# A change to a kernel

A Trainium2 kernel in Tile. Each change is traced through the code before it is run; then its result is given, and at the end why.

## The inputs

From the reference program:

~~~python
D_MODEL = 1024
BATCH = 1
SEQ = 1024
DEPTH = 2
N_META = 16
D_RNN = D_MODEL
LRU_HEADS = 16
LRU_HEAD_DIM = D_RNN // LRU_HEADS
CONV_A = 4
LRU_C = 8.0
D_CONV = D_MODEL
CONV_B = 3
N_GROUPS = 4
EXPERTS_PER_GROUP = 8
N_EXPERTS = N_GROUPS * EXPERTS_PER_GROUP
TOP_K = 2
D_EXPERT = D_MODEL // 2
BLK = 128
N_MIXERS = 2
N_A_LAYERS = (DEPTH + 1) // 2
N_B_LAYERS = DEPTH // 2
ALPHA = (2.0 * DEPTH) ** 0.25
BETA = (8.0 * DEPTH) ** -0.25
LN_EPS = 1e-5
kernel_name = "hybrid_rglru_shortconv_hmoe_deepnorm"
_drawn_inputs = setup_inputs
def setup_inputs(seed: int = 0) -> dict:
    key = jax.random.key(seed)
    ks = jax.random.split(key, 24)
    def nrm(k, shape, scale):
        return jax.random.normal(k, shape, jnp.float32) * scale
    u = jax.random.uniform(ks[10], (N_A_LAYERS, D_RNN), jnp.float32, 0.9, 0.999)
    a0 = u ** (1.0 / LRU_C)
    lru_lambda = jnp.log(a0) - jnp.log1p(-a0)
    return {
        "x": nrm(ks[0], (BATCH, SEQ, D_MODEL), 1.0),
        "meta_tokens": nrm(ks[1], (N_META, D_MODEL), 1.0),
        "lru_w_in": nrm(ks[2], (N_A_LAYERS, D_MODEL, 2 * D_RNN), D_MODEL ** -0.5),
        "lru_conv_w": nrm(ks[3], (N_A_LAYERS, CONV_A, D_RNN), CONV_A ** -0.5),
        "lru_conv_b": nrm(ks[4], (N_A_LAYERS, D_RNN), 0.01),
        "lru_w_a": nrm(ks[5], (N_A_LAYERS, LRU_HEADS, LRU_HEAD_DIM, LRU_HEAD_DIM), LRU_HEAD_DIM ** -0.5),
        "lru_b_a": nrm(ks[6], (N_A_LAYERS, D_RNN), 0.01),
        "lru_w_i": nrm(ks[7], (N_A_LAYERS, LRU_HEADS, LRU_HEAD_DIM, LRU_HEAD_DIM), LRU_HEAD_DIM ** -0.5),
        "lru_b_i": nrm(ks[8], (N_A_LAYERS, D_RNN), 0.01),
        "lru_lambda": lru_lambda,
        "lru_w_out": nrm(ks[9], (N_A_LAYERS, D_RNN, D_MODEL), BETA * D_RNN ** -0.5),
        "sc_w_in": nrm(ks[11], (N_B_LAYERS, D_MODEL, 3 * D_CONV), D_MODEL ** -0.5),
        "sc_conv_w": nrm(ks[12], (N_B_LAYERS, CONV_B, D_CONV), CONV_B ** -0.5),
        "sc_w_out": nrm(ks[13], (N_B_LAYERS, D_CONV, D_MODEL), BETA * D_CONV ** -0.5),
        "moe_w_group": nrm(ks[14], (DEPTH, D_MODEL, N_GROUPS), D_MODEL ** -0.5),
        "moe_b_group": nrm(ks[15], (DEPTH, N_GROUPS), 0.01),
        "moe_w_expert": nrm(ks[16], (DEPTH, D_MODEL, N_EXPERTS), D_MODEL ** -0.5),
        "moe_b_expert": nrm(ks[17], (DEPTH, N_GROUPS, EXPERTS_PER_GROUP), 0.01),
        "moe_w_gate": nrm(ks[18], (DEPTH, N_EXPERTS, D_MODEL, D_EXPERT), D_MODEL ** -0.5),
        "moe_w_up": nrm(ks[19], (DEPTH, N_EXPERTS, D_MODEL, D_EXPERT), D_MODEL ** -0.5),
        "moe_w_down": nrm(ks[20], (DEPTH, N_EXPERTS, D_EXPERT, D_MODEL), BETA * D_EXPERT ** -0.5),
        "ln_g": 1.0 + nrm(ks[21], (DEPTH, 2, D_MODEL), 0.02),
        "ln_b": nrm(ks[22], (DEPTH, 2, D_MODEL), 0.02),
    }
def setup_inputs(seed=0):
    import zlib
    import numpy as np
    out = dict(_drawn_inputs(seed))
    spreads = {}
    factors = {'meta_tokens': 2.791,
     'lru_conv_b': 3.072,
     'lru_b_a': 49.766,
     'lru_b_i': 52.925,
     'moe_b_group': 29.095,
     'moe_b_expert': 8.0}
    for name, (base, spread) in spreads.items():
        noise = np.random.default_rng([zlib.crc32(name.encode()), seed]).standard_normal(out[name].shape)
        drawn = base * np.exp(spread * noise) if base else spread * noise
        out[name] = __import__('jax').numpy.asarray(drawn.astype(out[name].dtype))
    for name, factor in factors.items():
        out[name] = (out[name] * factor).astype(out[name].dtype)
    return out
~~~

## The kernel

This version passes the check below. Parts that the changes do not touch are left out, as marked.

~~~python
import math
from contextlib import ExitStack
import concourse.bass as bass
import concourse.tile as tile
from concourse import mybir
from concourse.bass import ds
from concourse.masks import make_identity
from concourse._compat import with_exitstack
F32 = mybir.dt.float32
F32R = mybir.dt.float32r
BF = mybir.dt.bfloat16
I32 = mybir.dt.int32
AF = mybir.ActivationFunctionType
OP = mybir.AluOpType
AX = mybir.AxisListType
D = 1024
S = 1024
NM = 16
T = S + NM
KD = D // 128
NG = 4
NE = 32
F = 512
KF = F // 128
SLOT = 128
ALPHA = math.sqrt(2.0)
EPS = 1e-5
PAGE = 1040
NPAGES = 45
BIG = 1 << 20
META = 8
BLOCKS = [[[META, 0, 1], [2], [3], [4], [5], [6], [7]], [[0, 1, 2], [3], [4], [5], [6], [7]]]
ROUTES = [[[META, 0, 1], [2, 3], [4, 5], [6, 7]], [[0, 1, 2], [3, 4, 5], [6, 7]]]
START = 5
SKEW = 3
LAG = 3
STEP = (4, 0)
AH0 = [[META, 0, 1, 2, 3], [4, 5]]
AH1 = [range(8), []]
RESIDUALS = [(META, 0, 1), (0, 1, 2, 3)]
PAIRS = [(META, 0, 1), range(8)]
DIRECT = (6, 7)
G0 = math.sqrt(2.0 / math.pi)
G1 = G0 * 0.044715
@with_exitstack
def hybrid(ctx, tc, x, meta_tokens, lru_w_in, lru_conv_w, lru_conv_b, lru_w_a, lru_b_a, lru_w_i, lru_b_i,
           lru_lambda, lru_w_out, sc_w_in, sc_conv_w, sc_w_out, moe_w_group, moe_b_group, moe_w_expert,
           moe_b_expert, moe_w_gate, moe_w_up, moe_w_down, ln_g, ln_b, out, dbg=None, cap=SLOT, stop=None):
    nc = tc.nc
    dbg = dbg or {}
    NLV = -(-(S + 2) // SLOT) if cap == SLOT else -(-(S + 2 - cap) // SLOT) + 1
    NCOL = NLV * NE
    NOV = (2 * (S + 2)) // SLOT if cap == SLOT else 64
    cst = ctx.enter_context(tc.tile_pool(name="cst", bufs=1))
    pgs = ctx.enter_context(tc.tile_pool(name="pgs", bufs=1))
    sml = ctx.enter_context(tc.tile_pool(name="sml", bufs=2))
    psp = ctx.enter_context(tc.tile_pool(name="psp", bufs=1, space=bass.MemoryType.PSUM))
    drm = ctx.enter_context(tc.tile_pool(name="drm", bufs=1, space=bass.MemoryType.DRAM))
    ctx.enter_context(tc.manual_schedule())
    V, A, P, PE, SP = nc.vector, nc.scalar, nc.gpsimd, nc.tensor, nc.sync
    A_LIVE, B_LIVE, OUT_LIVE = NPAGES - 15, NPAGES - 9, NPAGES - 10
    live = [0]
    spacer = cst.tile([1, 1], F32, name="spacer")
    def page(dt=F32, name="pg"):
        live[0] += 1
        assert live[0] <= NPAGES, f"{live[0]} pages at {name}"
        return pgs.tile([128, PAGE], dt, name=name, tag="pg", bufs=NPAGES)
    def free(*ts):
        live[0] -= len(ts)
    def bank(name="bk"):
        return psp.tile([128, 512], F32, name=name, tag="bk", bufs=8)
    def f(ap):
        return ap.bitcast(F32)
    def split(src, hi, lo, eng=V):
        A.activation(hi, src, AF.Copy)
        eng.tensor_tensor(lo, src, f(hi), op=OP.subtract)
    def dump(name, ap):
        if name in dbg:
            SP.dma_start(dbg[name], ap)
    items = []
    def item(src, shape):
        items.append(dict(src=src, shape=shape))
        return len(items) - 1
    def wcol(w, c0, n):
        return w[:, c0:c0 + n].rearrange("(k p) n -> p k n", p=128)
    def wrow(w, r0, nk):
        return w[r0:r0 + 128 * nk, :].rearrange("(k p) n -> p k n", p=128)
    u2_it, u1_it, sc_it = {}, {}, {}
    gate_it, up_it, down_it = {}, {}, {}
    for c in range(KD):
        u2_it[c] = item(wcol(lru_w_in[0], D + 128 * c, 128), (KD, 128))
        u1_it[c] = item(wcol(lru_w_in[0], 128 * c, 128), (KD, 128))
    wo_it = [item(wrow(lru_w_out[0], 128 * c, 1), (1, D)) for c in range(KD)]
    def moe_items(l):
        for e in range(NE + 1):
            if e < NE:
                gate_it[l, e] = [item(wrow(moe_w_gate[l, e], 256 * j, 2), (2, F)) for j in range(4)]
            if e > 0:
                down_it[l, e - 1] = [item(wrow(moe_w_down[l, e - 1], 128 * j, 1), (1, D)) for j in range(4)]
            if e < NE:
                up_it[l, e] = [item(wrow(moe_w_up[l, e], 256 * j, 2), (2, F)) for j in range(4)]
    moe_items(0)
    for c in range(KD):
        sc_it[c] = [item(wcol(sc_w_in[0], q * D + 128 * c, 128), (KD, 128)) for q in (2, 1, 0)]
    so_it = [item(wrow(sc_w_out[0], 128 * c, 1), (1, D)) for c in range(KD)]
    moe_items(1)
    n_loaded = [0]
    n_split = [0]
    def load_next():
        it = items[n_loaded[0]]
        k, n = it["shape"]
        it["raw"] = page(name="wraw")
        it["v"] = lambda t: t[:, :k * n].rearrange("p (k n) -> p k n", k=k)
        SP.dma_start(it["v"](it["raw"]), it["src"])
        n_loaded[0] += 1
    def split_next(eng):
        if n_loaded[0] == n_split[0]:
            load_next()
        it = items[n_split[0]]
        it["hi"], it["lo"] = page(F32R, "whi"), page(F32R, "wlo")
        w = it["shape"][0] * it["shape"][1]
        split(it["raw"][:, :w], it["hi"][:, :w], it["lo"][:, :w], eng)
        free(it["raw"])
        it["h"], it["l"] = it["v"](it["hi"]), it["v"](it["lo"])
        n_split[0] += 1
    limit = [wo_it[-1] + 1]
    def pump(maxlive):
        while live[0] < maxlive and n_loaded[0] < limit[0]:
            load_next()
    def need(i, ahead=1, eng=V):
        while n_split[0] <= min(i + ahead, limit[0] - 1):
            split_next(eng)
        return items[i]
    def drop(i):
        free(items[i]["hi"], items[i]["lo"])
    ident = cst.tile([128, 128], F32, name="ident")
    make_identity(nc, ident)
    alpha = cst.tile([128, 128], F32, name="alpha")
    V.tensor_scalar(alpha, ident, ALPHA, None, op0=OP.mult)
    xt = {}
    def load_x(j):
        xt[j] = page(name="xt")
        if j == 8:
            SP.dma_start(xt[j][:NM, :D], meta_tokens)
        else:
            SP.dma_start(xt[j][:, :D], x[0, 128 * j:128 * j + 128, :])
    for j in (8, 0, 1):
        load_x(j)
    load_next()
    load_next()
    for j in range(2, 8):
        load_x(j)
    par_pg = page(name="par_r")
    par_r = par_pg[:104, :128]
    par_r2 = par_pg[:32, 128:256]
    for r0, src in ((0, lru_conv_w[0].rearrange("t (c p) -> (t c) p", p=128)),
                    (32, lru_conv_b[0].rearrange("(c p) -> c p", p=128)),
                    (40, lru_b_a[0].rearrange("(c p) -> c p", p=128)),
                    (48, lru_b_i[0].rearrange("(c p) -> c p", p=128)),
                    (56, lru_lambda[0].rearrange("(c p) -> c p", p=128)),
                    (64, sc_conv_w[0].rearrange("t (c p) -> (t c) p", p=128)),
                    (88, ln_g[0, 1].rearrange("(c p) -> c p", p=128)),
                    (96, ln_b[0, 1].rearrange("(c p) -> c p", p=128))):
        P.dma_start(par_r[r0:r0 + src.shape[0]], src)
    for w, src in enumerate((ln_g, ln_b)):
        for l in range(2):
            r0 = 16 * w + 8 * l
            P.dma_start(par_r2[r0:r0 + 8], src[l, 0].rearrange("(c p) -> c p", p=128))
    par = cst.tile([128, 136], F32, name="par")
    hb2 = cst.tile([128, 2, KD], F32, name="hb2")
    ecst = cst.tile([128, KD], F32, name="ecst")
    V.memset(ecst, math.e)
    mhalf = cst.tile([128, 1], F32, name="mhalf")
    V.memset(mhalf, -0.5)
    gw, gw_raw = {}, []
    recs, wr, rbias, tabs, hdr, ysd = [], [], [], [], [], []
    h2d = drm.tile([S, D], F32, name="h2d")
    iota32, iota32b, onef, vmask, pcol, lcol, thr = (cst.tile([128, n], F32, name=nm) for nm, n in
                                   (("iota32", NE), ("iota32b", NE), ("onef", NE), ("vmask", 1), ("pcol", 1), ("lcol", 1),
                                    ("thr", 16)))
    tri, ones = (cst.tile([128, 128], BF, name=nm) for nm in ("tri", "ones"))
    xg = [cst.tile([128, D], F32, name=f"xg{i}") for i in range(2)]
    wsum = [cst.tile([128, NG + NE], F32, name=f"ws{l}") for l in range(2)]
    jpg = []
    def load_gates():
        for nm, w in (("a", lru_w_a), ("i", lru_w_i)):
            t = page(name="gwraw")
            P.memset(t[:, :D], 0.0)
            tv = t[:, :D].rearrange("p (c n) -> p c n", c=KD)
            for s in range(2):
                P.dma_start(tv[64 * s:64 * s + 64, :, 64 * s:64 * s + 64],
                            w[0].rearrange("(c s) d e -> s d c e", s=2)[s])
            gw_raw.append(t)
    def small_constants():
        P.iota(iota32, pattern=[[1, NE]], base=0, channel_multiplier=0, allow_small_or_imprecise_dtypes=True)
        jpg.append(page(name="jp"))
        jp = jpg[0][:, :128]
        P.iota(jp, pattern=[[1, 128]], base=0, channel_multiplier=-1, allow_small_or_imprecise_dtypes=True)
        V.memset(ones, 1.0)
        P.iota(thr, pattern=[[SLOT, 16]], base=cap, channel_multiplier=0, allow_small_or_imprecise_dtypes=True)
        for l in range(2):
            rows = S + (2 if l == 0 else 0)
            r = cst.tile([128, 9, 2, 4], F32, name=f"rec{l}")
            V.memset(r, 0.0)
            ri = r.bitcast(I32)
            for w, st in ((0, 0), (1, rows)):
                if l == 0:
                    P.iota(ri[:, 0:1, :, w], pattern=[[0, 1], [st, 2]], base=S, channel_multiplier=1)
                o = 1 - l
                P.iota(ri[:, o:o + 8, :, w], pattern=[[128, 8], [st, 2]], base=0, channel_multiplier=1)
            recs.append(r)
            w = cst.tile([128, KD, NG + NE], F32, name=f"wr{l}")
            P.dma_start(w[:, :, :NG], moe_w_group[l].rearrange("(k p) n -> p k n", p=128))
            P.dma_start(w[:, :, NG:], moe_w_expert[l].rearrange("(k p) n -> p k n", p=128))
            wr.append(w)
            b = cst.tile([128, NG + NE], F32, name=f"rb{l}")
            bg, be = moe_b_group[l], moe_b_expert[l]
            P.dma_start(b[:, :NG], bass.AP(tensor=bg.tensor, offset=bg.offset, ap=[[0, 128], [1, NG]]))
            P.dma_start(b[:, NG:], bass.AP(tensor=be.tensor, offset=be.offset, ap=[[0, 128], [1, NE]]))
            rbias.append(b)
            tabs.append(drm.tile([SLOT * NCOL, 4], F32, name=f"tab{l}"))
            hdr.append(drm.tile([rows, D], F32, name=f"hd{l}"))
            ysd.append(drm.tile([2 * rows, D], F32, name=f"ys{l}"))
# ... lines 224 to 233 left out
    def late_constants():
        jp = jpg[0]
        V.tensor_scalar(iota32b, iota32, 64.0, None, op0=OP.add)
        V.tensor_scalar(tri, jp[:, :128], 0.0, None, op0=OP.is_gt)
        V.tensor_scalar(vmask, jp[:, 0:1], -2.0, None, op0=OP.is_gt)
        V.tensor_scalar(pcol, jp[:, 0:1], -1.0, None, op0=OP.mult)
        V.tensor_scalar(lcol, jp[:, 0:1], -float(SLOT), float(cap), op0=OP.mult, op1=OP.add)
        V.memset(onef, 1.0)
        free(jp)
    lnp = {}
    def load_ln(l, n):
        for key, w in (("g", ln_g), ("b", ln_b)):
            t = page(name="ln" + key)
            src = w[l, n]
            SP.dma_start(t[:, :D], bass.AP(tensor=src.tensor, offset=src.offset, ap=[[0, 128], [1, D]]))
            lnp[key] = t
    def ln_stats(s, dst, n=128):
        st = sml.tile([128, 2, 6], F32, name="bnst", bufs=3)
        for i in range(2):
            V.bn_stats(st[:n, i], s[i][:n] if isinstance(s, list) else s[:n, 512 * i:512 * i + 512])
        mv = sml.tile([128, 2], F32, name="bnmv", bufs=4)
        V.bn_aggr(mv[:n], st[:n])
        ve = sml.tile([128, 1], F32, name="ve", bufs=4)
        V.tensor_scalar(ve[:n], mv[:n, 1:2], EPS, None, op0=OP.add)
        rs = sml.tile([128, 1], F32, name="rs", bufs=6)
        P.tensor_tensor(rs[:n], ve[:n], mhalf[:n], op=OP.pow)
        dst["mv"], dst["rs"] = mv, rs
    def ln_shift(d, n=128):
        nb = sml.tile([128, 1], F32, name="nb", bufs=6)
        V.scalar_tensor_tensor(nb[:n], d["mv"][:n, 0:1], -1.0, d["rs"][:n], op0=OP.mult, op1=OP.mult)
        d["nb"] = nb
    def ln_normal(s, d, n=128):
        ln_shift(d, n)
        A.activation(s[:n, :D], s[:n, :D], AF.Identity, bias=d["nb"][:n], scale=d["rs"][:n])
    def ln_affine(s, h, e0, e1):
        e0.tensor_tensor(s[:, :D], s[:, :D], lnp["g"][:, :D], op=OP.mult)
        e1.tensor_tensor(h[:, :D], s[:, :D], lnp["b"][:, :D], op=OP.add)
    def skew(n, stages):
        return [(lambda st=st, i=t - st: stages[st](i)) for t in range(n + len(stages) - 1)
                for st in reversed(range(len(stages))) if 0 <= t - st < n]
    macc = {}
    def transposes(src):
        bks = []
        for a in range(2):
            bk = bank("tr")
            for i in range(4):
                k = 4 * a + i
                PE.transpose(bk[:, 128 * i:128 * i + 128], src[:, 128 * k:128 * k + 128], ident)
            bks.append(bk)
        return bks
    def sm(shape, name, dt=F32, bufs=1):
        return sml.tile([128] + shape, dt, name=name, bufs=bufs)
    def route_logits(l, m, i, hT, st):
        if i == 0:
            st["lg"] = bank("lg")
        v = hT[:, :D].rearrange("p (k n) -> p k n", k=KD)
        n = NG + NE
        for k in range(KD):
            PE.matmul(st["lg"][:, n * i:n * i + n], v[:, k], wr[l][:, k, :], start=k == 0, stop=k == KD - 1)
    def route_pick(l, m, pos, tiles, nrm, st):
# ... lines 294 to 301 left out
        def bc(ap, w):
            return ap[:, :, None].to_broadcast([128, m, w])
        def row(ap, w):
            return ap[:, None, :w].to_broadcast([128, m, w])
# ... lines 306 to 311 left out
        def gate_steps():
            V.tensor_scalar(rg, tg, -1.0, 1.0, op0=OP.mult, op1=OP.add)
            yield
            V.reciprocal(rg, rg)
            yield
            V.scalar_tensor_tensor(tg, tg, 1.0, rg, op0=OP.add, op1=OP.mult)
            yield
            V.tensor_reduce(sg, tg, axis=AX.X, op=OP.add)
            yield
            V.reciprocal(sg, sg)
            yield
# ... lines 323 to 332 left out
        for i in range(2):
# ... lines 334 to 336 left out
            if i == 0:
                next(gates, None)
            else:
                V.tensor_tensor(dv[:, 0], vals[:, 0], vals[:, 1], op=OP.subtract)
                A.activation(dv[:, 1], dv[:, 0], AF.Tanh, scale=-0.5)
                A.activation(dv[:, 0], dv[:, 0], AF.Tanh, scale=0.5)
            V.scalar_tensor_tensor(tmp, tmp, -64.0, row(iota32b, NE), op0=OP.mult, op1=OP.add)
            next(gates, None)
            V.tensor_reduce(ix[:, i], tmp, axis=AX.X, op=OP.min)
            next(gates, None)
            V.tensor_tensor(oh[:, i], row(iota32, NE), bc(ix[:, i], NE), op=OP.is_equal)
            if i == 0:
                V.scalar_tensor_tensor(em, oh[:, 0], -3e30, em, op0=OP.mult, op1=OP.add)
        M = sm([m, NE], "M", BF, bufs=2)
        V.tensor_tensor(M, oh[:, 0], oh[:, 1], op=OP.add)
        if META in tiles:
            i = tiles.index(META)
            V.tensor_scalar(M[:, i], M[:, i], vmask, None, op0=OP.mult)
        st["M"] = M
        V.tensor_scalar(dv, dv, 0.5, 0.5, op0=OP.mult, op1=OP.add)
        V.tensor_tensor(recs[l][:, pos:pos + m, :, 2].rearrange("p m i -> p i m"), dv,
                        sg[:, None, :].to_broadcast([128, 2, m]), op=OP.mult)
        st.update(oh=oh, ix=ix)
    scat = []
    def route_send(l, m, pos, tiles, st):
        oh, ix, M = st["oh"], st["ix"], st["M"]
        rk = bank("rk")
        prev = macc.get(l)
        for i in range(m):
            o = rk[:, NE * i:NE * i + NE]
            PE.matmul(o, tri, M[:, i], start=True, stop=prev is None and i == 0)
            for q in range(i):
                PE.matmul(o, ones, M[:, q], start=False, stop=prev is None and q == i - 1)
            if prev is not None:
                PE.matmul(o, ones, prev, start=False, stop=True)
        acc = sm([NE], "macc", BF, bufs=2)
        parts = [M[:, i] for i in range(m)] + ([prev] if prev is not None else [])
        V.tensor_tensor(acc, parts[0], parts[1], op=OP.add)
        for p in parts[2:]:
            V.tensor_tensor(acc, acc, p, op=OP.add)
        macc[l] = acc
        V.tensor_tensor(oh, oh, rk[:, None, :m * NE].rearrange("p i (m e) -> p i m e", m=m)
                        .to_broadcast([128, 2, m, NE]), op=OP.mult)
        r2 = sm([2, m], "r2")
        V.tensor_reduce(r2, oh, axis=AX.X, op=OP.add)
        lq = sm([2, m, 16], "lq")
        V.tensor_tensor(lq, r2[:, :, :, None].to_broadcast([128, 2, m, 16]),
                        thr[:, None, None, :].to_broadcast([128, 2, m, 16]), op=OP.is_ge)
        lv = sm([2, m], "lv")
        V.tensor_reduce(lv, lq, axis=AX.X, op=OP.add)
        if cap != SLOT:
            ge = sm([2, m], "gec")
            V.tensor_scalar(ge, lv, 1.0, float(SLOT - cap), op0=OP.is_ge, op1=OP.mult)
            V.tensor_tensor(r2, r2, ge, op=OP.add)
        V.scalar_tensor_tensor(r2, r2, float(NCOL), ix, op0=OP.mult, op1=OP.add)
        di = sm([2, m], "di", I32, bufs=2)
        V.scalar_tensor_tensor(di, lv, float(NE - SLOT * NCOL), r2, op0=OP.mult, op1=OP.add)
        for t, j in enumerate(tiles):
            n = 2 if j == META else 128
            for i in range(2):
                P.memset(spacer, 0.0)
                dm = P.indirect_dma_start(out=tabs[l], out_offset=bass.IndirectOffsetOnAxis(ap=di[:n, i, t:t + 1], axis=0),
                                          in_=recs[l][:n, pos + t, i, :], in_offset=None)
                for o in scat:
                    tc.declare_no_dep(dm.ins, o.ins, reason="rows of other slots")
                scat.append(dm)
    def overflow_list(l):
        ps = bank("cnt")
        cnt, nbp, tp = ps[:, :NE], ps[:, NE:2 * NE], ps[0:1, 2 * NE:2 * NE + 2 * NOV].rearrange("p (a b) -> p a b", a=2)
        PE.matmul(cnt, ones, macc[l], start=True, stop=True)
        lev = sm([NE], "olev", BF)
        V.tensor_scalar(lev, cnt, lcol, None, op0=OP.is_gt)
        PE.matmul(nbp, ones, lev, start=True, stop=True)
        nb, cum, jj, m1, m2 = (sm([NE], f"ov{i}") for i in range(5))
        el = sm([2], "oel")
        V.tensor_copy(nb, nbp)
        V.tensor_tensor_scan(cum, onef, nb, 0.0, op0=OP.mult, op1=OP.add)
        nn = cst.tile([1, 1], I32, name=f"nn{l}")
        V.tensor_copy(nn, cum[0:1, NE - 1:NE])
        V.tensor_tensor(jj, nb, cum, op=OP.subtract)
        V.tensor_scalar(jj, jj, pcol, None, op0=OP.add)
        V.tensor_tensor(m2, jj, nb, op=OP.is_lt)
        V.scalar_tensor_tensor(m1, jj, 0.0, m2, op0=OP.is_ge, op1=OP.mult)
        V.tensor_tensor(m2, m1, iota32, op=OP.mult)
        V.scalar_tensor_tensor(m1, jj, 1.0, m1, op0=OP.add, op1=OP.mult)
        V.tensor_reduce(el[:, 0:1], m2, axis=AX.X, op=OP.add)
        V.tensor_reduce(el[:, 1:2], m1, axis=AX.X, op=OP.add)
        V.scalar_tensor_tensor(el[:, 1:2], el[:, 1:2], float(NE), el[:, 0:1], op0=OP.mult, op1=OP.add)
        for q in range(2):
            PE.matmul(tp[:, q], el[:, q:q + 1], ident[:, :NOV], start=True, stop=True)
        li = cst.tile([1, 2, NOV], I32, name=f"li{l}")
        V.tensor_copy(li, tp)
        return li, nn
    over = {}
    def overflow(l, li, nn, rows):
        n = nc.values_load(nn[0:1, 0:1], min_val=0, max_val=NOV)
        with tc.For_i(0, n, 1) as i:
            e = SP.value_load(li[0:1, 0, ds(i, 1)], min_val=0, max_val=NE - 1)
            col = SP.value_load(li[0:1, 1, ds(i, 1)], min_val=0, max_val=NCOL - 1)
            tb = sm([4], "tbo")
            SP.dma_start(tb, tabs[l].rearrange("(s c) w -> s c w", s=SLOT)[:, ds(col, 1), :].rearrange("s c w -> s (c w)"))
            tbi = tb.bitcast(I32)
            og = page(name="oxg")
            P.memset(og[:, :D], 0.0)
            P.indirect_dma_start(out=og[:, :D], out_offset=None, in_=hdr[l],
                                 in_offset=bass.IndirectOffsetOnAxis(ap=tbi[:, 0:1], axis=0),
                                 bounds_check=rows - 1, oob_is_err=False)
            xT, hp = page(name="oxT"), page(name="ohp")
            ow = [page(name="ow") for _ in range(2)]
            nw = [0]
            def wload(src, k):
                wp = ow[nw[0] % 2][:, :D].rearrange("p (k n) -> p k n", k=k)
                nw[0] += 1
                SP.dma_start(wp, src)
                return wp
            xv = xT[:, :D].rearrange("p (k n) -> p k n", k=KD)
            tb2 = transposes(og)
            for a, bk in enumerate(tb2):
                V.tensor_copy(xv[:, 4 * a:4 * a + 4, :], bk.rearrange("p (k n) -> p k n", k=4))
            gu = []
            for w in (moe_w_gate, moe_w_up):
                bk = bank("ogu")
                for j in range(4):
                    wv = wload(w[l, ds(e, 1), 256 * j:256 * j + 256, :].rearrange("o (k p) n -> p (o k) n", p=128), 2)
                    for k in range(2):
                        PE.matmul(bk, xv[:, 2 * j + k], wv[:, k], start=j + k == 0, stop=j == 3 and k == 1)
                gu.append(bk)
            hb, hT = hp[:, :F], hp[:, F:2 * F]
            A.activation(hb, gu[0], AF.Silu)
            V.tensor_tensor(hb, hb, gu[1], op=OP.mult)
            bk = bank("otr")
            for q in range(KF):
                PE.transpose(bk[:, 128 * q:128 * q + 128], hb[:, 128 * q:128 * q + 128], ident)
            V.tensor_copy(hT, bk)
            for q in range(KF):
                wv = wload(moe_w_down[l, ds(e, 1), 128 * q:128 * q + 128, :].rearrange("o p n -> p o n"), 1)
                for a in range(2):
                    PE.matmul(tb2[a], hT[:, 128 * q:128 * q + 128], wv[:, 0, 512 * a:512 * a + 512],
                              start=q == 0, stop=q == KF - 1)
            for a in range(2):
                V.tensor_scalar(og[:, 512 * a:512 * a + 512], tb2[a], tb[:, 2:3], None, op0=OP.mult)
            P.indirect_dma_start(out=ysd[l], out_offset=bass.IndirectOffsetOnAxis(ap=tbi[:, 1:2], axis=0),
                                 in_=og[:, :D], in_offset=None, bounds_check=2 * rows - 1, oob_is_err=False)
            free(xT, hp, og, *ow)
    def moe(l, rows, ahead):
        tab = cst.tile([128, NE, 4], F32, name=f"tabs{l}")
        tv = tab.bitcast(I32)
        SP.dma_start(tab.rearrange("p e w -> p (e w)"),
                     tabs[l].rearrange("(s c) w -> s (c w)", s=SLOT)[:, :NE * 4])
        X = {}
        def gather(e):
            P.indirect_dma_start(out=xg[e % 2], out_offset=None, in_=hdr[l],
                                 in_offset=bass.IndirectOffsetOnAxis(ap=tv[:, e, 0:1], axis=0),
                                 bounds_check=rows - 1, oob_is_err=False)
        def xpose(e):
            xh, xl = page(F32R, "xh"), page(F32R, "xl")
            for a, bk in enumerate(transposes(xg[e % 2])):
                split(bk, xh[:, 512 * a:512 * a + 512], xl[:, 512 * a:512 * a + 512])
            X[e] = (xh, xl)
        def proj(e, its, bk, part=range(4)):
            xh, xl = X[e]
            for j in part:
                it = need(its[j], LEAD)
                for k in range(2):
                    kk = 2 * j + k
                    sl = slice(128 * kk, 128 * kk + 128)
                    PE.matmul(bk, xh[:, sl], it["h"][:, k], start=kk == 0, stop=False)
                    PE.matmul(bk, xl[:, sl], it["h"][:, k], start=False, stop=False)
                    PE.matmul(bk, xh[:, sl], it["l"][:, k], start=False, stop=kk == KD - 1)
                drop(its[j])
                pump(MOE_LIVE)
        LEAD, MOE_LIVE = 3, NPAGES - 7
        HB = {}
        def act(e, gb, ub):
            hb = sm([F], "hb")
            A.activation(hb, gb, AF.Silu)
            V.tensor_tensor(hb, hb, ub, op=OP.mult)
            HB[e] = hb
        def hpose(e):
            bk = bank("htr")
            hb = HB.pop(e)
            for q in range(KF):
                PE.transpose(bk[:, 128 * q:128 * q + 128], hb[:, 128 * q:128 * q + 128], ident)
            hp = page(F32R, "hp")
            split(bk, hp[:, :F], hp[:, F:2 * F])
            HB[e] = hp
        ysc = []
        def down(e):
            hp = HB.pop(e)
            hh, hl = hp[:, :F], hp[:, F:2 * F]
            yb = [bank("yb") for _ in range(2)]
            for q in range(KF):
                it = need(down_it[l, e][q], LEAD)
                sl = slice(128 * q, 128 * q + 128)
                for st, w in ((hh, "h"), (hl, "h"), (hh, "l")):
                    for a in range(2):
                        PE.matmul(yb[a], st[:, sl], it[w][:, 0, 512 * a:512 * a + 512],
                                  start=q == 0 and st is hh and w == "h", stop=q == KF - 1 and w == "l")
                drop(down_it[l, e][q])
                pump(MOE_LIVE)
            free(hp)
            y = page(name="y")
            for a in range(2):
                A.activation(y[:, 512 * a:512 * a + 512], yb[a], AF.Copy, scale=tab[:, e, 2:3])
            P.memset(spacer, 0.0)
            st = P.indirect_dma_start(out=ysd[l], out_offset=bass.IndirectOffsetOnAxis(ap=tv[:, e, 1:2], axis=0),
                                      in_=y[:, :D], in_offset=None, bounds_check=2 * rows - 1, oob_is_err=False)
            free(y)
            for o in ysc:
                tc.declare_no_dep(st.ins, o.ins, reason="rows of other slots")
            ysc.append(st)
        gather(0)
        need(gate_it[l, 0][0], 1)
        overflow(l, *over[l], rows)
        gather(1)
        xpose(0)
        gather(2)
        pump(MOE_LIVE)
        for e in range(NE + 1):
            if e < NE:
                gb = bank("gb")
                proj(e, gate_it[l, e], gb, range(3))
            if e > 0:
                hpose(e - 1)
            if e < NE:
                proj(e, gate_it[l, e], gb, range(3, 4))
            if e > 0:
                down(e - 1)
            if e < NE:
                if e + 1 < NE:
                    xpose(e + 1)
                    if e + 3 < NE:
                        gather(e + 3)
                ub = bank("ub")
                proj(e, up_it[l, e], ub)
                free(*X.pop(e))
                if e == NE - 1:
                    ahead(SP)
                act(e, gb, ub)
        ahead(P)
    def router(l):
        n = NG + NE
        cols = [par[:, c0 + 8 * l:c0 + 8 * l + 8] for c0 in (104, 120)]
        for i, c_ in enumerate(cols):
            t = page(name="gb")
            v = t[:, :D].rearrange("p (k n) -> p k n", k=KD)
            V.tensor_copy(v, c_[:, :, None].to_broadcast([128, KD, 128]))
            yield
            bk = bank("rb")[:, :n]
            for k in range(KD):
                PE.matmul(bk, v[:, k], wr[l][:, k, :], start=k == 0, stop=k == KD - 1)
            free(t)
            if i == 0:
                V.tensor_copy(wsum[l], bk)
            else:
                V.tensor_tensor(rbias[l], rbias[l], bk, op=OP.add)
            yield
        V.tensor_tensor(wr[l], wr[l], cols[0][:, :, None].to_broadcast([128, KD, n]), op=OP.mult)
    def gsplit(hi, lo, src, a, b):
        split(src[:, a:b], hi[:, a:b], lo[:, a:b])
    def out_proj(l, gp, its, resid, cuts, last_chunk, upto):
        UNIT = 0.22
        seq = sum(BLOCKS[l], [])
        todo, clk, cnt = [], [0.0], [0]
        gs, res, nrm, hts, st, ys = {}, {}, {}, {}, {}, {}
        group = {j: r for r in ROUTES[l] for j in r}
        def at(t, fn, *args):
            cnt[0] += 1
            todo.append((t, cnt[0], fn, args))
        def run(upto):
            while True:
                due = sorted(x_ for x_ in todo if x_[0] <= upto)
                if not due:
                    return
                todo.remove(due[0])
                due[0][2](*due[0][3])
        def fetch(j):
            res[j] = page(name="res")
            resid(j, res[j])
        def whole(j):
            gs[j] = (page(F32R, "gh"), page(F32R, "gl"))
            gsplit(*gs[j], gp[j], 0, D)
            free(gp[j])
        def s1(j, halves=range(2)):
            for a in halves:
                sl = slice(512 * a, 512 * a + 512)
                V.scalar_tensor_tensor(res[j][:, sl], res[j][:, sl], ALPHA, ys[j][a], op0=OP.mult, op1=OP.add)
        def s2(j):
            nrm[j] = {}
            ln_stats(res[j], nrm[j])
        def s3(j):
            ln_normal(res[j], nrm[j])
            if j != seq[-1]:
                s4(j, P)
        def s4(j, eng):
            ln_affine(res[j], res[j], eng, eng)
            n = 2 if j == META else 128
            P.dma_start(hdr[l][128 * j:128 * j + n, :], res[j][:n, :D])
            free(res[j])
        def tr(j, halves=range(2)):
            if j not in hts:
                hts[j] = page(name="hTr")
            for a in halves:
                bk = bank("tr")
                for i in range(4):
                    k = 4 * a + i
                    PE.transpose(bk[:, 128 * i:128 * i + 128], res[j][:, 128 * k:128 * k + 128], ident)
                A.activation(hts[j][:, 512 * a:512 * a + 512], bk, AF.Copy)
        def lg(j):
            r = group[j]
            route_logits(l, len(r), r.index(j), hts[j], st.setdefault(r[0], {}))
            free(hts[j])
        def pick(r):
            route_pick(l, len(r), seq.index(r[0]), r, nrm, st[r[0]])
        def send(r):
            route_send(l, len(r), seq.index(r[0]), r, st[r[0]])
        first = BLOCKS[l][0]
        for j in first:
            gs[j] = (page(F32R, "gh"), page(F32R, "gl"))
            gsplit(*gs[j], gp[j], 0, cuts[0])
        need(its[0], 2, P)
        late = last_chunk()
        have = [0]
        def finish():
            for _ in late[have[0]]:
                pass
            for j in first:
                gsplit(*gs[j], gp[j], *cuts[have[0]:have[0] + 2])
            have[0] += 1
            if have[0] == len(late):
                free(*(gp[j] for j in first))
        final, nb_ = seq[-1], len(BLOCKS[l])
        for bi, tiles in enumerate(BLOCKS[l]):
            last = bi == nb_ - 1
            for j in tiles:
                ys[j] = [bank("wo") for _ in range(2)]
            for a, k in [(a, k) for a in (("l", 0, 1) if last else ("",)) for k in range(KD)]:
                it = need(its[k], 3, P) if bi == 0 else items[its[k]]
                if bi == 0 and have[0] < len(late) and 128 * k == cuts[have[0]]:
                    finish()
                work = []
                k0, k1 = k == 0, k == KD - 1
                for j in tiles:
                    gh, gl = (x_[:, 128 * k:128 * k + 128] for x_ in gs[j])
                    if last and a == "l":
                        work += [(j, b, gh, "l", k0, False) for b in range(2)]
                    elif last:
                        work += [(j, a, gh, "h", False, False), (j, a, gl, "h", False, k1)]
                    else:
                        work += [(j, b, gh, "h", k0, False) for b in range(2)]
                        work += [(j, b, gl, "h", False, False) for b in range(2)]
                        work += [(j, b, gh, "l", False, k1) for b in range(2)]
                for j, b, stt, w, beg, end in work:
                    PE.matmul(ys[j][b], stt, it[w][:, 0, 512 * b:512 * b + 512], start=beg, stop=end)
                if a == "l":
                    free(it["lo"])
                if a == 1:
                    free(it["hi"])
                clk[0] += UNIT * len(work)
                if a == 0 and k == KD - 1:
                    s1(final, [0])
                if a == 1 and k == 3:
                    tr(final, [0])
                if bi == 0 and 4 <= k < 4 + len(first):
                    fetch(first[k - 4])
                if bi == 0 and k == KD - 1:
                    load_ln(l, 0)
                    limit[0] = upto
                for _ in range(4):
                    if bi == 0 and have[0] < len(late) and next(late[have[0]], None) is None:
                        finish()
                        break
                if not last and k == (KD - 1 if bi == 0 else 3):
                    for j in BLOCKS[l][bi + 1]:
                        whole(j)
                        fetch(j)
                run(clk[0])
                if bi:
                    pump(OUT_LIVE)
            for j in tiles:
                free(*gs[j])
            t0 = clk[0]
            for i, j in enumerate(tiles):
                t1 = t0 + 3.0 * i
                half = ([1],) if last else ()
                at(t1, s1, j, *half)
                at(t1 + 0.1, s2, j)
                at(t1 + 2.6, tr, j, *half)
                at(t1 + 4.0, s3, j)
                r = group[j]
                at(t1 + 4.5, lg, j)
                if j == r[-1]:
                    at(t1 + 6.0, pick, r)
                    at(t1 + 12.0 + len(r), send, r)
        pump(OUT_LIVE)
        run(1e9)
        s4(seq[-1], V)
        over[l] = overflow_list(l)
        free(lnp["g"], lnp["b"])
        scat.clear()
        pump(NPAGES - 7)
    def nrow(j):
        return 2 if j == META else 128
    def load_h(l, j, eng=SP):
        t = page(name="hres")
        eng.dma_start(t[:nrow(j), :D], hdr[l][128 * j:128 * j + nrow(j), :])
        return t
    def combine(l, order):
        rows = S + (2 if l == 0 else 0)
        y, st = {}, {}
        def load(j):
            n = nrow(j)
            y[j] = [page(name="cy") for _ in range(2)]
            for q in range(2):
                SP.dma_start(y[j][q][:n, :D], ysd[l][q * rows + 128 * j:q * rows + 128 * j + n, :])
            if j not in order:
                order[j] = load_h(l, j)
        def residual(j):
            n = nrow(j)
            st[j] = [bank("cb") for _ in range(2)]
            for h in range(2):
                PE.matmul(st[j][h][:n], alpha[:n, :n], order[j][:n, 512 * h:512 * h + 512], start=True, stop=False)
        def pair(j):
            n = nrow(j)
            a, b = (t[:n, :D] for t in y[j])
            if j in PAIRS[l]:
# ... lines 763 to 765 left out
                for q, t in enumerate((a, b)):
                    for h in range(2):
                        PE.matmul(st[j][h][:n], ident[:n, :n], t[:, 512 * h:512 * h + 512], start=new and q == 0,
                                  stop=q == 1)
            else:
                P.tensor_tensor(a, a, b, op=OP.add)
            free(y[j][1])
        def add(j):
# ... lines 774 to 778 left out
            elif j in PAIRS[l]:
                for t, p in zip(src, st[j]):
                    V.scalar_tensor_tensor(t, t, ALPHA, p[:n], op0=OP.mult, op1=OP.add)
            else:
                V.scalar_tensor_tensor(s, s, ALPHA, y[j][0][:n, :D], op0=OP.mult, op1=OP.add)
            free(y[j][0])
            st[j] = {"src": src}
            ln_stats(src, st[j], n)
        def norm(j):
            n = nrow(j)
            if j not in RESIDUALS[l]:
                ln_normal(order[j], st[j], n)
                return
            ln_shift(st[j], n)
            for h in range(2):
                A.activation(order[j][:n, 512 * h:512 * h + 512], st[j]["src"][h], AF.Identity, bias=st[j]["nb"][:n],
                             scale=st[j]["rs"][:n])
        def affine(j, dst):
            for h in range(2):
                sl = slice(512 * h, 512 * h + 512)
                V.scalar_tensor_tensor(order[j][:, sl], order[j][:, sl], st[j]["mv"][:, 0:1], lnp["g"][:, sl],
                                       op0=OP.subtract, op1=OP.mult)
            for h in range(2):
                sl = slice(512 * h, 512 * h + 512)
                V.scalar_tensor_tensor(order[j][:, sl], order[j][:, sl], st[j]["rs"], lnp["b"][:, sl],
                                       op0=OP.mult, op1=OP.add)
                SP.dma_start(dst[:, sl], order[j][:, sl])
        return load, pair, add, norm, affine, residual
    GRP = [(0, 272), (272, 656), (656, 1040)]
    xh = [page(F32R, "xTh") for _ in range(KD)]
    xl = [page(F32R, "xTl") for _ in range(KD)]
    def x_group(g, mid=None):
        lo_, hi_ = GRP[g]
        mem = [(8, NM, 0)] if g == 0 else []
        mem += [(j, 128, NM + 128 * j) for j in range(8) if lo_ <= NM + 128 * j < hi_]
        for k in range(KD):
# ... lines 815 to 822 left out
    def in_proj(it, hh, hl, grps, bks):
        for k in range(KD):
            for st, mv in (("h", hh), ("h", hl), ("l", hh)):
                for g in grps:
                    a, b = GRP[g]
                    PE.matmul(bks[g][:, :b - a], it[st][:, k], mv[k][:, a:b],
                              start=k == 0 and st == "h" and mv is hh, stop=k == KD - 1 and st == "l")
    def params():
        bk = bank("par")
        PE.transpose(bk[:, :104], par_r, ident[:104, :104])
        PE.transpose(bk[:, 104:136], par_r2, ident[:32, :32])
        V.tensor_copy(par, bk[:, :136])
        free(par_pg)
        V.tensor_scalar(hb2, par[:, 40:56].rearrange("p (a c) -> p a c", a=2), 0.5, None, op0=OP.mult)
    def softplus():
        lam = par[:, 56:64]
        w1, w2, w3 = (cst.tile([128, KD], F32, name=f"sp{i}") for i in range(3))
# ... lines 840 to 856 left out
    def par_col(r0, c):
        return par[:, r0 + c:r0 + c + 1]
    def lru_evac(c, bks):
        u2, xc = page(name="u2"), page(name="xc")
        for g, (a, b) in enumerate(GRP):
            A.activation(u2[:, a:b], bks[g][:, :b - a], AF.Copy)
            A.activation(xc[:, a:b], bks[g][:, :b - a], AF.Identity, bias=par_col(32, c), scale=par_col(24, c))
        return u2, xc
    def lru_conv(c, u2, xc):
        for q in (1, 2, 3):
            V.scalar_tensor_tensor(xc[:, q:T], u2[:, :T - q], par_col(24 - 8 * q, c), xc[:, q:T],
                                   op0=OP.mult, op1=OP.add)
        free(u2)
        ch, cl = page(F32R, "xch"), page(F32R, "xcl")
        split(xc[:, :T], ch[:, :T], cl[:, :T])
        return xc, ch, cl
    def lru_gelu_evac(bks):
        u1, sq = page(name="u1"), page(name="sq")
        for g, (a, b) in enumerate(GRP):
            A.activation(u1[:, a:b], bks[g][:, :b - a], AF.Copy)
            A.activation(sq[:, a:b], bks[g][:, :b - a], AF.Square, scale=math.sqrt(G1))
        return u1, sq
    def lru_gelu(u1, sq):
        V.scalar_tensor_tensor(sq[:, :T], sq[:, :T], G0, u1[:, :T], op0=OP.add, op1=OP.mult)
        A.activation(sq[:, :T], sq[:, :T], AF.Tanh)
        yield True
        V.scalar_tensor_tensor(u1[:, :T], sq[:, :T], 1.0, u1[:, :T], op0=OP.add, op1=OP.mult)
        free(sq)
        yield True
# ... lines 886 to 898 left out
    def lru_decay(c, r, sp, d, q):
        A.activation(d[:, :T], r[:, :T], AF.Exp, bias=sp[1][:, c:c + 1], scale=sp[1][:, c:c + 1])
        A.activation(r[:, :T], r[:, :T], AF.Tanh, bias=sp[0][:, c:c + 1], scale=sp[0][:, c:c + 1])
        V.tensor_scalar(d[:, :T], d[:, :T], 0.5, 0.5, op0=OP.mult, op1=OP.add)
        yield True
        V.scalar_tensor_tensor(q[:, :T], r[:, :T], 1.0, d[:, :T], op0=OP.add, op1=OP.mult)
        yield True
        V.scalar_tensor_tensor(d[:, :T], q[:, :T], 2.0, d[:, :T], op0=OP.subtract, op1=OP.mult)
        yield True
        V.tensor_tensor(q[:, :T], r[:, :T], d[:, :T], op=OP.mult)
        V.tensor_tensor(d[:, :T], q[:, :T], d[:, :T], op=OP.mult)
        yield True
    def lru_scan(c, xc, u1, r, gi, d, q):
# ... lines 912 to 920 left out
        if c == 0:
            for j in range(9):
                gp[j] = page(name="g")
        for j in (META, 0, 1, 2, 3, 4, 5, 6, 7):
            t0 = NM - 2 if j == META else NM + 128 * j
            V.scalar_tensor_tensor(gp[j][:, 128 * c:128 * c + 128], u1[:, t0:t0 + 128], 0.5, r[:, t0:t0 + 128],
                                   op0=OP.mult, op1=OP.mult)
# ... lines 928 to 952 left out
    def drain(*gens):
        for g_ in gens:
            for _ in g_:
                pass
    def chain(*gens):
        for g_ in gens:
            yield from g_
# ... lines 960 to 1000 left out
        def rest():
            d_, q_ = page(name="d"), page(name="q")
            yield from lru_gelu(*u1)
            yield from lru_decay(c, r, sp, d_, q_)
            yield from lru_scan(c, cv[0], u1[0], r, gi, d_, q_)
        return [scan, rest()]
    def resid0(j, r):
        if j == META:
            SP.dma_start(r[:2, :D], meta_tokens[NM - 2:NM, :])
            SP.dma_start(r[2:128, :D], x[0, 0:126, :])
        else:
            SP.dma_start(r[:, :D], x[0, 128 * j:128 * j + 128, :])
    out_proj(0, gp, wo_it, resid0, [768, 896, D], last_chunk, sc_it[1][0] + 1)
# ... lines 1014 to 1019 left out
    def ahead(l, tiles, eng):
        order.update((j, load_h(l, j, eng)) for j in tiles[eng is P])
    moe(0, S + 2, lambda eng: ahead(0, AH0, eng))
    if "ys0" in dbg:
        SP.dma_start(dbg["ys0"], ysd[0])
    if stop == "moe0":
        return
    GRP = [(0, 258), (258, 642), (642, 1026)]
    MEM = [[META, 0, 1], [2, 3, 4], [5, 6, 7]]
# ... lines 1029 to 1031 left out
    def h_group(g, ws, bks):
        lo_, hi_ = GRP[g]
        def products(k):
            for it, bk in zip(ws, bks):
                for st, mv in (("h", hh), ("h", hl), ("l", hh)):
                    PE.matmul(bk[:, :hi_ - lo_], it[st][:, k], mv[k][:, lo_:hi_], start=k == 0 and st == "h" and mv is hh,
                              stop=k == KD - 1 and st == "l")
        for k in range(KD):
            bk = bank("htr")
            for j in MEM[g]:
                n = 2 if j == META else 128
                t0 = 0 if j == META else 2 + 128 * j
                PE.transpose(bk[:, t0 - lo_:t0 - lo_ + n], order[j][:n, 128 * k:128 * k + 128], ident[:n, :n])
            t = page(name="hev")
            A.activation(t[:, :hi_ - lo_], bk[:, :hi_ - lo_], AF.Identity, bias=par_col(96, k), scale=par_col(88, k))
            split(t[:, :hi_ - lo_], hh[k][:, lo_:hi_], hl[k][:, lo_:hi_])
            free(t)
            if k >= LAG:
                products(k - LAG)
            yield True
        if META in MEM[g]:
            free(order[META])
        for k in range(KD - LAG, KD):
            products(k)
            yield True
    def h_store(j):
        s = order[j]
        P.tensor_tensor(s[:, :D], s[:, :D], lnp["g"][:, :D], op=OP.mult)
        P.tensor_tensor(s[:, :D], s[:, :D], lnp["b"][:, :D], op=OP.add)
        P.dma_start(h2d[128 * j:128 * j + 128, :], s[:, :D])
        free(s)
    stores = list(range(8))
    zt, gp = {}, {}
    def sc_evac(c, q, g, bk):
        a, b = GRP[g]
        if q == 0:
            if g == 0:
                zt[c] = page(name="v")
            A.activation(zt[c][:, a:b], bk[:, :b - a], AF.Copy)
        elif q == 1:
            V.tensor_tensor(zt[c][:, a:b], bk[:, :b - a], zt[c][:, a:b], op=OP.mult)
    def sc_conv(c):
        z = zt[c]
        zc = page(name="zc")
        V.tensor_scalar(zc[:, :S], z[:, 2:S + 2], par_col(80, c), None, op0=OP.mult)
        V.scalar_tensor_tensor(zc[:, :S], z[:, 1:S + 1], par_col(72, c), zc[:, :S], op0=OP.mult, op1=OP.add)
        V.scalar_tensor_tensor(zc[:, :S], z[:, 0:S], par_col(64, c), zc[:, :S], op0=OP.mult, op1=OP.add)
        free(z)
        zt[c] = zc
    def sc_gate(c, bks):
        zc = zt.pop(c)
        for j in range(8):
            if c == 0:
                gp[j] = page(name="g")
            g = next(i for i, m in enumerate(MEM) if j in m)
            o = 2 + 128 * j - GRP[g][0]
            V.tensor_tensor(gp[j][:, 128 * c:128 * c + 128], zc[:, 128 * j:128 * j + 128], bks[g][:, o:o + 128],
                            op=OP.mult)
            if j % 3 == 2:
                yield True
        free(zc)
# ... lines 1093 to 1098 left out
    def h_part(g):
        bks = [bank("ip") for _ in first]
        yield from h_group(g, ws, bks)
        for (c, q), bk in zip(first, bks):
            sc_evac(c, q, g, bk)
            yield True
    parts = []
    def step(n):
        for _ in range(n):
            if parts and next(parts[0], None) is None:
                parts.pop(0)
    AHEAD = 4
    for i in range(len(seq) + SKEW):
        for q in (range(AHEAD) if i == 0 else [i + AHEAD - 1]):
            if q < len(seq):
                load(seq[q])
        if i < len(seq):
            pair(seq[i])
        if 2 <= i < len(seq) + 2:
            add(seq[i - 2])
        step(STEP[0])
        if SKEW <= i < len(seq) + SKEW:
            norm(seq[i - SKEW])
        step(STEP[1])
        if i >= START and (i - START) % 3 == 0 and (i - START) // 3 < 3:
            parts.append(h_part((i - START) // 3))
    step(99)
    load_ln(0, 1)
# ... lines 1127 to 1129 left out
    for c in range(KD):
        for q in range(3):
# ... lines 1132 to 1137 left out
            if q == 1:
                sc_conv(c)
            pump(B_LIVE - (8 if c < 2 else 0))
            if stores:
                h_store(stores.pop(0))
                if not stores:
                    free(lnp["g"], lnp["b"])
        if c == KD - 1:
            free(*hh, *hl)
        else:
            for _ in sc_gate(c, b_):
                pass
    def resid1(j, r):
        SP.dma_start(r[:, :D], h2d[128 * j:128 * j + 128, :])
# ... lines 1152 to 1155 left out
    def last(j):
        dst = out[0, 128 * j:128 * j + 128, :]
        if j in DIRECT:
            affine(j, dst)
            free(order[j])
            return
        h = page(name="h")
        ln_affine(order[j], h, V, P)
        SP.dma_start(dst, h[:, :D])
        free(order[j], h)
# ... lines 1166 to 1179 left out
_INS = ['x', 'meta_tokens', 'lru_w_in', 'lru_conv_w', 'lru_conv_b', 'lru_w_a', 'lru_b_a', 'lru_w_i', 'lru_b_i',
        'lru_lambda', 'lru_w_out', 'sc_w_in', 'sc_conv_w', 'sc_w_out', 'moe_w_group', 'moe_b_group', 'moe_w_expert',
        'moe_b_expert', 'moe_w_gate', 'moe_w_up', 'moe_w_down', 'ln_g', 'ln_b']
_OUTS = [((1, 1024, 1024), 'float32')]
def kernel(**inputs):
# ... lines 1185 to 1191 left out
    for name in _INS:
        a = _np.ascontiguousarray(inputs[name])
        arrays[f"in_{name}_dram"] = a
        args.append(nc.dram_tensor(f"in_{name}_dram", a.shape, _mybir.dt.from_np(a.dtype), kind="ExternalInput").ap())
    for i, (shape, dtype) in enumerate(_OUTS):
        dt = _mybir.dt.from_np(_np.dtype(dtype))
        args.append(nc.dram_tensor(f"out_{i}_dram", shape, dt, kind="ExternalOutput").ap())
# ... lines 1199 to 1203 left out
~~~

## The check

Each version is built for the chip and then run in the instruction-level simulator with its race detector on. The run must end, and the outputs must be finite and agree with the reference within bounds. A version can fail by a data race, a semaphore race, a deadlock, NaN or inf, wrong values, a read of memory that it has not written, or a refusal by the build. The simulator fills memory that was never written with NaN and refuses most reads of bytes that still belong to an earlier tile. Tile gives a tile its slot at its first write; tiles of one tag take their slots in the order in which the code first writes them, while other ready work may be reordered; a deadlock over slots is found when the kernel is built.

## Change 1, to the kernel above

~~~diff
--- before.py
+++ after.py
@@ -31,10 +31,10 @@
 META = 8
 BLOCKS = [[[META, 0, 1], [2], [3], [4], [5], [6], [7]], [[0, 1, 2], [3], [4], [5], [6], [7]]]
 ROUTES = [[[META, 0, 1], [2, 3], [4, 5], [6, 7]], [[0, 1, 2], [3, 4, 5], [6, 7]]]
-START = 5
+START = 6
 SKEW = 3
-LAG = 3
-STEP = (4, 0)
+LAG = 4
+STEP = (5, 0)
 AH0 = [[META, 0, 1, 2, 3], [4, 5]]
 AH1 = [range(8), []]
 RESIDUALS = [(META, 0, 1), (0, 1, 2, 3)]
~~~

### Trace

1. The diff has one hunk of constants.
 - `START = 5` becomes 6: the loop trip at which `h_part` generators are appended to `parts`.
 - `LAG = 3` becomes 4: in `h_group`, how far `products` trails the transposes; touches `bk`-tag PSUM banks and pages `hh`, `hl`.
 - `STEP = (4, 0)` becomes (5, 0): generator steps per trip.
 - `SKEW` stays 3. No shape, semaphore or DMA line is edited.

2. LAG. Does every k still get exactly one `products` call, in order? The loop runs `if k >= LAG: products(k - LAG)`: k=4 gives products(0), k=5 gives 1, k=7 gives 3. The tail `range(KD - LAG, KD)` is 4..7. All eight are issued once, `start` at k=0 and `stop` at k=7. Each follows the `split` that writes `hh[k]`, `hl[k]`. Yields per group rise from 8+3=11 to 8+4=12.

3. LAG and banks. Could the later first write of the `ip` banks deadlock the 8 slots of tag `bk`? Five `htr` banks are now written before products(0) rather than four. Each `htr` bank has one reader, the `A.activation` into `t`, issued in the same k before the next transpose. No `htr` release needs an `ip` bank. The length of `first` is in left-out lines, but it is unchanged, and one more `htr` ahead of the `ip` banks adds no dependence back onto them. The wait is finite.

4. STEP. Five `next` calls per trip go to `parts[0]`, which is popped when exhausted. Does group 0 see its tiles normalised? `MEM[0]` is META, 0, 1. Taking `seq` as the nine tiles in MEM order (its definition is left out), their `norm` falls at i=3, 4, 5. Group 0 is appended at the end of i=6 and first stepped at i=7, after those. `MEM[1]` is 2, 3, 4, normalised at i=6, 7, 8; group 1 is appended at i=9 and stepped from i=10 at the earliest. Both are safe. Anything unfinished is drained by `step(99)`: two groups of twelve plus evacuations, less the 25 steps of i=7 to 11, fit unless `first` were very long.

5. START, all trips. The loop is `for i in range(len(seq) + SKEW):`. `norm(seq[i - SKEW])` must reach each of the tiles META and 0 to 7 that `MEM` names, so `len(seq)` is 9 and i runs 0 to 11. The append test is `if i >= START and (i - START) % 3 == 0 and (i - START) // 3 < 3`.
 - Before: i = 5, 8, 11 append groups 0, 1, 2; 11 is the very last trip.
 - After: i = 6 appends group 0, i = 9 appends group 1, and group 2 would need i = 12.
 Trip 12 does not exist. Is group 2 appended elsewhere? After the loop comes `step(99)`, which only advances generators already in `parts`, then `load_ln(0, 1)`. No printed line calls `h_part(2)`.

6. What does group 2 write? `GRP[2]` is (642, 1026). Only `h_group(2)` does `split(t..., hh[k][:, lo_:hi_], hl[k][:, lo_:hi_])` for columns 642 to 1025, and only `h_part(2)` calls `sc_evac(c, q, 2, bk)` for the pairs in `first`. Both ranges are therefore unwritten in tiles `hh`, `hl` and `zt[c]`.

7. Who reads those bytes? `sc_conv` reads `z[:, 2:S + 2]`, columns 2 to 1025 of `zt[c]`; for the chunk covered by `first`, its part from 642 up was never written. The remaining projections use `hh`, `hl` as moving operands; that call sits in left-out lines 1132 to 1137, yet `sc_gate` needs banks for every group of `MEM`, so columns 642 and up are consumed there too. These tiles are `pg` pages, one tag with 45 recycled slots. By then the slots have held weights and other tiles, so the unwritten columns still belong to an earlier tile, and the simulator refuses such a read. If a byte had never been written at all, that is the same class.

8. Remaining places. Page counts: META's `order` page is freed later by one trip, while the group 2 `hev` pages vanish; the total cannot be formed from the printed lines. `h_store` of tiles 5 to 7 still runs on normalised pages, with no new hazard.

9. Weighing. LAG and STEP hold up. START drops group 2 on every schedule, since it is a Python-level loop bound. The first consequence is a read of page columns that the current tile never wrote, before any output could be compared. Only an unseen line calling `h_part(2)` would alter that. Forecast: a failing read of unwritten or stale tile data.

Verdict before the run: it reads memory that it has not written, or goes out of bounds (chance of passing: 4 in 100).

### Result

The version read memory that it had not written, or went out of bounds.

~~~text
RuntimeError: Attempt to read data for sbuf tensor hTh_9759 (id: 1742) accessed memory that's potentially conflicting with
  - xc_2190 (line 67, id: 200)
  - wlo_9666 (line 67, id: 1721)
~~~

## Trying a fix

Step 5 found it: with `START = 6`, group 2 is never appended. `hTh_9759` (id 1742), likely an `hh` page, is read where its slot still holds `xc_2190` (id 200) and `wlo_9666` (id 1721). A repair must supply trip 12; extending the loop keeps the later start.

~~~diff
--- before.py
+++ after.py
@@ -1109,5 +1109,5 @@
                 parts.pop(0)
     AHEAD = 4
-    for i in range(len(seq) + SKEW):
+    for i in range(max(len(seq) + SKEW, START + 7)):
         for q in (range(AHEAD) if i == 0 else [i + AHEAD - 1]):
             if q < len(seq):
~~~

The last append falls at `START + 6`, trip 12, and `step(99)` then drains group 2. In that trip `load`, `pair`, `add` and `norm` are all guarded off, so no tile is treated twice. All loads are issued by trip 5, before any group page, so the page peak there does not move. The remaining risk is a slot order over `htr` and `ip` banks under `LAG = 4`, which this fault may have hidden; it looks small. Chance of passing: 91 in 100.

The patched version passed the check.

The run confirms that group 2 is now made and drained and that the outputs agree; the patched version was not run on a chip. The patch cures the fault and keeps `START = 6`, `LAG = 4` and `STEP = (5, 0)`. Trip 12 also gives the generators already in `parts` five more steps. None of the three changed constants was tested alone. That a repair must supply trip 12 was too strict: appending `h_part(2)` to `parts` after the loop, before `step(99)`, would also make the group. That `hTh_9759` is an `hh` page is a guess at left-out lines.

## Why change 1 failed

The rule, from the message and the stated check, is that for most reads a tile's bytes must be written by that tile before they are read, as for the `hTh` read here. Before the change `START = 5` made the groups at trips 5, 8 and 11, so the last append just fitted the last trip and `step(99)` ran it. A chip would be harmed: the missing instructions are absent from the program, so the matmuls would multiply leftover bytes (not run).

The trace in hindsight. The forecast was right. Steps 5 and 6 decided it and hold; step 7 names the stale class that the message shows.

Step 8 is false where it says "META's `order` page is freed later by one trip". Group 0 is appended one trip later, but its generator takes five steps a trip instead of four. META's free comes on the ninth call, the resume after the eighth yield. At the old pace of four from i = 6 that call falls at i = 8, and at the new pace of five from i = 7 it also falls at i = 8. It is the same trip.

Steps 4, 5 and 7 lean on left-out lines for `seq` and the remaining projections; the message settles that `hTh` bytes were read while still unwritten. Step 3's bank argument leaned on the unseen length of `first`; the patched version passed with `LAG = 4`, so no slot deadlock arose there.

To carry over. When a start constant of a software-pipelined Python loop moves, list every trip that meets the append test and compare the last one with the loop's final index; a dropped stage leaves its tile columns unwritten.
